# Per-head q, k and v projections moved to split float32r products, with the operand buffers re-laid in SBUF and the uses of the wide banks renumbered

A Trainium2 kernel in raw Bass, reviewed for correctness before it was run.

## The reference

~~~python
import jax, jax.numpy as jnp
from jax import lax
import numpy as np
D_MODEL = 1024
BATCH = 1
SEQ = 1024
DEPTH = 2
N_TOKEN_MIXERS = 2
N_MLSTM_LAYERS = (DEPTH + N_TOKEN_MIXERS - 1) // N_TOKEN_MIXERS
N_POOL_LAYERS = DEPTH // N_TOKEN_MIXERS
EXPAND = 2
E_A = EXPAND * D_MODEL
N_HEADS_A = 8
DV_A = E_A // N_HEADS_A
DK_A = DV_A // 2
CONV_K = 4
CHUNK = 128
A_IN_COLS = 3 * E_A + 2 * N_HEADS_A
E_B = EXPAND * D_MODEL
POOL_WINDOWS = (2, 4, 8, 16)
N_GROUPS_B = len(POOL_WINDOWS)
CG_B = E_B // N_GROUPS_B
B_IN_COLS = 2 * E_B
LN_EPS = 1e-5
DEEPNORM_ALPHA = (2.0 * DEPTH) ** 0.25
DEEPNORM_BETA = (8.0 * DEPTH) ** -0.25
kernel_name = "hybrid_mlstm_multiscale_pool_deepnorm"
def _layer_norm(x, g, b):
    xf = x.astype(jnp.float32)
    mu = xf.mean(-1, keepdims=True)
    var = jnp.square(xf - mu).mean(-1, keepdims=True)
    y = (xf - mu) * lax.rsqrt(var + LN_EPS) * g.astype(jnp.float32) + b.astype(jnp.float32)
    return y.astype(x.dtype)
def _causal_dwconv(u, w, b):
    y = lax.conv_general_dilated(
        u, w[:, None, :], window_strides=(1,), padding=[(CONV_K - 1, 0)],
        dimension_numbers=("NWC", "WIO", "NWC"), feature_group_count=u.shape[-1])
    return y + b
def _mlstm_chunkwise(q, k, v, log_i, log_f):
    B, S, H, DK = q.shape
    DV = v.shape[-1]
    NC = S // CHUNK
    def to_chunks(a):
        a = a.reshape((B, NC, CHUNK, H) + a.shape[3:])
        return jnp.moveaxis(jnp.moveaxis(a, 1, 0), 3, 2)
    qc, kc, vc = to_chunks(q), to_chunks(k), to_chunks(v)
    lic, lfc = to_chunks(log_i), to_chunks(log_f)
    causal = jnp.tril(jnp.ones((CHUNK, CHUNK), dtype=bool))
    def step(carry, inp):
        C, n, m = carry
        qq, kk, vv, li, lf = inp
        bcum = jnp.cumsum(lf, axis=-1)
        g = bcum + m[..., None]
        D = bcum[..., :, None] - bcum[..., None, :] + li[..., None, :]
        D = jnp.where(causal, D, -jnp.inf)
        m_t = jnp.maximum(g, D.max(-1))
        w_intra = jnp.exp(D - m_t[..., None])
        w_inter = jnp.exp(g - m_t)
        s = jnp.einsum("bhtd,bhsd->bhts", qq, kk) * w_intra
        num = (jnp.einsum("bhts,bhsv->bhtv", s, vv)
               + w_inter[..., None] * jnp.einsum("bhtd,bhdv->bhtv", qq, C))
        den = s.sum(-1) + w_inter * jnp.einsum("bhtd,bhd->bht", qq, n)
        h = num / jnp.maximum(jnp.abs(den), jnp.exp(-m_t))[..., None]
        bL = bcum[..., -1]
        a = bL[..., None] - bcum + li
        m_new = jnp.maximum(bL + m, a.max(-1))
        w_c = jnp.exp(bL + m - m_new)
        w_s = jnp.exp(a - m_new[..., None])
        C_new = w_c[..., None, None] * C + jnp.einsum("bhs,bhsd,bhsv->bhdv", w_s, kk, vv)
        n_new = w_c[..., None] * n + jnp.einsum("bhs,bhsd->bhd", w_s, kk)
        return (C_new, n_new, m_new), h
    init = (jnp.zeros((B, H, DK, DV), jnp.float32),
            jnp.zeros((B, H, DK), jnp.float32),
            jnp.zeros((B, H), jnp.float32))
    _, hc = lax.scan(step, init, (qc, kc, vc, lic, lfc))
    return jnp.moveaxis(hc, 2, 3).transpose(1, 0, 2, 3, 4).reshape(B, S, H, DV)
def _mlstm_branch(x, w_in, conv_w, conv_b, w_q, w_k, w_v, b_i, b_f, norm_g, skip, w_out):
    B, S, _ = x.shape
    H = N_HEADS_A
    proj = x @ w_in
    xm = proj[..., :E_A]
    z = proj[..., E_A:2 * E_A]
    o_pre = proj[..., 2 * E_A:3 * E_A]
    i_pre = (proj[..., 3 * E_A:3 * E_A + H] + b_i).astype(jnp.float32)
    f_pre = (proj[..., 3 * E_A + H:] + b_f).astype(jnp.float32)
    xc = jax.nn.silu(_causal_dwconv(xm, conv_w, conv_b))
    xch = xc.reshape(B, S, H, DV_A)
    xmh = xm.reshape(B, S, H, DV_A)
    q = jnp.einsum("bshc,hcd->bshd", xch, w_q).astype(jnp.float32) * (DK_A ** -0.5)
    k = jnp.einsum("bshc,hcd->bshd", xch, w_k).astype(jnp.float32)
    v = jnp.einsum("bshc,hcv->bshv", xmh, w_v).astype(jnp.float32)
    h = _mlstm_chunkwise(q, k, v, i_pre, jax.nn.log_sigmoid(f_pre))
    mu = h.mean(-1, keepdims=True)
    var = jnp.square(h - mu).mean(-1, keepdims=True)
    hn = ((h - mu) * lax.rsqrt(var + LN_EPS)).reshape(B, S, E_A) * norm_g.astype(jnp.float32)
    hb = (jax.nn.sigmoid(o_pre.astype(jnp.float32)) * hn).astype(x.dtype) + skip * xc
    return (hb * jax.nn.silu(z)) @ w_out
def _pool_branch(x, w_in, w_group, scale, w_out):
    B, S, _ = x.shape
    proj = x @ w_in
    u = proj[..., :E_B]
    z = proj[..., E_B:]
    uf = u.astype(jnp.float32)
    csum = jnp.cumsum(uf, axis=1)
    pos = jnp.arange(S)
    means = []
    for gi, win in enumerate(POOL_WINDOWS):
        cg = csum[..., gi * CG_B:(gi + 1) * CG_B]
        prev = jnp.pad(cg, ((0, 0), (win, 0), (0, 0)))[:, :S]
        cnt = jnp.minimum(pos + 1, win).astype(jnp.float32)[None, :, None]
        means.append((cg - prev) / cnt)
    pooled = (jnp.concatenate(means, axis=-1) - uf).astype(x.dtype)
    pooled = pooled.reshape(B, S, N_GROUPS_B, CG_B)
    mixed = jnp.einsum("bsgc,gcd->bsgd", pooled, w_group).reshape(B, S, E_B) * scale
    return (mixed * jax.nn.silu(z)) @ w_out
def setup_inputs(seed: int = 0) -> dict:
    key = jax.random.key(seed)
    ks = jax.random.split(key, 20)
    NA, NB, H = N_MLSTM_LAYERS, N_POOL_LAYERS, N_HEADS_A
    nrm = lambda k, shape, s: jax.random.normal(k, shape, jnp.float32) * s
    f_bias = jnp.broadcast_to(jnp.linspace(3.0, 6.0, H, dtype=jnp.float32), (NA, H))
    return {
        "x": nrm(ks[0], (BATCH, SEQ, D_MODEL), 1.0),
        "mlstm_w_in": nrm(ks[1], (NA, D_MODEL, A_IN_COLS), D_MODEL ** -0.5),
        "mlstm_conv_w": nrm(ks[2], (NA, CONV_K, E_A), CONV_K ** -0.5),
        "mlstm_conv_b": nrm(ks[3], (NA, E_A), 0.01),
        "mlstm_w_q": nrm(ks[4], (NA, H, DV_A, DK_A), DV_A ** -0.5),
        "mlstm_w_k": nrm(ks[5], (NA, H, DV_A, DK_A), DV_A ** -0.5),
        "mlstm_w_v": nrm(ks[6], (NA, H, DV_A, DV_A), DV_A ** -0.5),
        "mlstm_b_i": nrm(ks[7], (NA, H), 0.1),
        "mlstm_b_f": f_bias + nrm(ks[8], (NA, H), 0.1),
        "mlstm_norm_g": 1.0 + nrm(ks[9], (NA, E_A), 0.02),
        "mlstm_skip": 1.0 + nrm(ks[10], (NA, E_A), 0.02),
        "mlstm_w_out": nrm(ks[11], (NA, E_A, D_MODEL), (E_A ** -0.5) * DEEPNORM_BETA),
        "pool_w_in": nrm(ks[12], (NB, D_MODEL, B_IN_COLS), D_MODEL ** -0.5),
        "pool_w_group": nrm(ks[13], (NB, N_GROUPS_B, CG_B, CG_B), CG_B ** -0.5),
        "pool_scale": 1.0 + nrm(ks[14], (NB, E_B), 0.02),
        "pool_w_out": nrm(ks[15], (NB, E_B, D_MODEL), (E_B ** -0.5) * DEEPNORM_BETA),
        "post_ln_g": 1.0 + nrm(ks[16], (DEPTH, D_MODEL), 0.02),
        "post_ln_b": nrm(ks[17], (DEPTH, D_MODEL), 0.02),
    }
def reference(x, mlstm_w_in, mlstm_conv_w, mlstm_conv_b, mlstm_w_q, mlstm_w_k, mlstm_w_v,
              mlstm_b_i, mlstm_b_f, mlstm_norm_g, mlstm_skip, mlstm_w_out,
              pool_w_in, pool_w_group, pool_scale, pool_w_out, post_ln_g, post_ln_b):
    for i in range(DEPTH):
        j = i // N_TOKEN_MIXERS
        if i % N_TOKEN_MIXERS == 0:
            branch = _mlstm_branch(x, mlstm_w_in[j], mlstm_conv_w[j], mlstm_conv_b[j],
                                   mlstm_w_q[j], mlstm_w_k[j], mlstm_w_v[j],
                                   mlstm_b_i[j], mlstm_b_f[j], mlstm_norm_g[j],
                                   mlstm_skip[j], mlstm_w_out[j])
        else:
            branch = _pool_branch(x, pool_w_in[j], pool_w_group[j], pool_scale[j], pool_w_out[j])
        x = _layer_norm(DEEPNORM_ALPHA * x + branch, post_ln_g[i], post_ln_b[i])
    return x
_drawn_inputs = setup_inputs
def setup_inputs(seed=0):
    import zlib
    import numpy as np
    out = dict(_drawn_inputs(seed))
    spreads = {}
    factors = {'mlstm_conv_b': 8.0,
     'mlstm_b_i': 64.0,
     'mlstm_norm_g': 31.357,
     'mlstm_skip': 29.076,
     'pool_scale': 27.288}
    for name, (base, spread) in spreads.items():
        noise = np.random.default_rng([zlib.crc32(name.encode()), seed]).standard_normal(out[name].shape)
        drawn = base * np.exp(spread * noise) if base else spread * noise
        out[name] = __import__('jax').numpy.asarray(drawn.astype(out[name].dtype))
    for name, factor in factors.items():
        out[name] = (out[name] * factor).astype(out[name].dtype)
    return out
~~~

## The kernel before

This version passed the check below.

Parts that the change does not touch are left out, as marked.

~~~python
from contextlib import ExitStack
import numpy as np
import concourse.bass as bass
import concourse.mybir as mybir
from concourse.alu_op_type import AluOpType as ALU
ACT = mybir.ActivationFunctionType
F32 = mybir.dt.float32
F32R = mybir.dt.float32r
P = 128
S = 1024
D = 1024
E = 2048
HEADS = 8
DV = E // HEADS
DK = DV // 2
CONV = 4
CHUNK = 128
NC = S // CHUNK
KT = D // P
ET = E // P
HALF = 512
SLOT = 1024
WINDOWS = (2, 4, 8, 16)
GROUPS = len(WINDOWS)
CG = E // GROUPS
PAD = 16
HALO = CONV - 1
EPS = 1e-5
ALPHA = 4.0 ** 0.25
FAR = 1e30
USE_X = [*range(8), *range(11, 19)]
USE_PAR = (8, 9)
USE_GATES = (10, 19)
USE_HEAD0 = 20
USES_PER_HEAD = 40
USE_LAST_OUT = USES_PER_HEAD * HEADS
BRIDGE = [("T", 0), ("T", 1), *(("O", i) for i in range(4)), ("T", 2), ("T", 3), *(("O", i) for i in range(4, 12)),
          *(("X", i) for i in range(3)),
          ("O", 12), ("O", 13), *(("X", i) for i in range(3, 6)), ("O", 14), ("O", 15), ("X", 6), ("X", 7),
          ("U", 0), *(("X", i) for i in range(8, 11)), ("U", 1), *(("X", i) for i in range(11, 16))]
BRIDGE_T, BRIDGE_O, BRIDGE_X, BRIDGE_U = ([k for k, (kind, _) in enumerate(BRIDGE) if kind == which]
                                          for which in "TOXU")
USE_POOL = USE_LAST_OUT + len(BRIDGE) - 2
LAST_PROJECT = [(0, 0), (1, 0), (0, 1), (1, 1), *((t, n) for t in range(2, NC) for n in range(2))]
USES_PER_GROUP = 56
SLOTS_PER_HEAD = 8
SLOT_LAST_OUT = SLOTS_PER_HEAD * HEADS - 2
SLOT_POOL = SLOTS_PER_HEAD * HEADS
SLOTS_PER_GROUP = 14
FIRST = dict(xm=(0, 2), z=4, q=8, k=10, v=12, o=16, s_xm=0, s_z=2, s_o=4, slots=6)
LATER = dict(xm=(0, 6), hn=2, out=8, z=24, q=28, k=30, v=32, o=36, s_xm=0, s_out=2, s_z=4, s_o=6, slots=8)
G_U, G_Z, G_MIX, G_OUT = 0, (8, 16), (12, 36), (20, 40)
GS_U, GS_Z, GS_MIX, GS_OUT = 0, (4, 7), (6, 11), (9, 12)
COL_W, COL_B, COL_G, COL_SKIP = 0, 4 * ET, 5 * ET, 6 * ET
COL_SCALE, COL_LNG, COL_LNB = P, P + ET, P + ET + KT
COLS = COL_LNB + KT
ACT_LN, ACT_EI, ACT_ROWS = 5, 6 + NC, 7 + 2 * NC
VEC_M, VEC_PREV, VEC_ROWS = 5, 7, 8
VEC_START, VEC_FIRST, VEC_LATER = 12, 61, 59
VEC_BETWEEN, VEC_GROUP = 2, 20
SET_IDENT, SET_PAR, SET_GATES, CONST_SETS = 2, 3, 4, 14
POOL_SETS = 4 + 3 * GROUPS + sum(win - 1 for win in WINDOWS)
LATE = NC - 1
class Uses:
    def __init__(self, base, quarter):
        self.base, self.quarter = base, quarter
    def full(self, k):
        return self.base + (k + 1)
    def taken(self, k):
        return self.quarter + (k // 4 + 1)
START = Uses(0, 0)
BETWEEN = Uses(USE_LAST_OUT, USE_LAST_OUT // 4)
def head_uses(h):
    if isinstance(h, int) and h == 0:
        return Uses(USE_HEAD0, USE_HEAD0 // 4)
    return Uses(h * USES_PER_HEAD, h * (USES_PER_HEAD // 4))
def group_uses(g):
    return Uses(g * USES_PER_GROUP + USE_POOL, g * (USES_PER_GROUP // 4) + USE_POOL // 4)
def build(nc, x, w_in, conv_w, conv_b, w_q, w_k, w_v, b_i, b_f, norm_g, skip, w_out,
          p_in, p_group, p_scale, p_out, ln_g, ln_b, out):
    m_rows = nc.dram_tensor("m_rows", (HEADS, S), F32, kind="Internal").ap()
    wc_rows = nc.dram_tensor("wc_rows", (HEADS, NC), F32, kind="Internal").ap()
    with ExitStack() as ctx:
        def sb(name, shape, dt=F32, where=ctx):
            return where.enter_context(nc.sbuf_tensor(name, shape, dt))
        def pb(name, shape):
            return ctx.enter_context(nc.psum_tensor(name, shape, F32))
        def sem(name):
            return ctx.enter_context(nc.semaphore(name))
# ... lines 90 to 96 left out
        w_lo = sb("w_lo", [P, 2, SLOT], F32R)
        gate_t = sb("gate_t", [P, 2, HALF])
        ident = sb("ident", [P, P])
        cols = sb("cols", [P, COLS])
        stats = sb("stats", [P, NC, 6])
        mv = sb("mv", [P, NC, 2])
        nhalf = sb("nhalf", [P, NC])
        rstd = sb("rstd", [P, NC])
        small = sb("small", [P, 4, NC])
        ln_stats = sb("ln_stats", [P, 2, 6])
        with ExitStack() as gates:
            e_buf = sb("e_buf", [P, 2, S], where=gates)
            f_buf = sb("f_buf", [P, 2, S], where=gates)
        y_hi = sb("y_hi", [P, 2, S], F32R)
        y_lo = sb("y_lo", [P, 2, S], F32R)
        with ExitStack() as own:
            def sa(name, shape, dt=F32):
                return sb(name, shape, dt, own)
            xm = sa("xm", [P, 2, HALO + S])
            xc = sa("xc", [P, 2, S])
            tmp_a = sa("tmp_a", [P, S])
            tmp_c = sa("tmp_c", [P, S])
            qT = sa("qT", [P, S])
            kT = sa("kT", [P, S])
            w_qkv = sa("w_qkv", [P, SLOT])
            m_bc = sa("m_bc", [P, S])
            v_sb = sa("v_sb", [P, NC, DV + 1])
            num = sa("num", [P, NC, DV + 1])
            mask = sa("mask", [P, P])
            dist = sa("dist", [P, P])
            wgt = sa("wgt", [P, P])
            sT = sa("sT", [P, P])
            kw = sa("kw", [P, P])
            state = sa("state", [P, DV + 1])
            gcol = sa("gcol", [P, NC, 4, HEADS])
            wc_bc = sa("wc_bc", [P, HEADS * NC])
            bias = sa("bias", [P, 1])
        with ExitStack() as own:
            def sB(name, shape, dt=F32):
                return sb(name, shape, dt, own)
            with ExitStack() as ahead:
                x_new = sb("x_new", [P, 4, HALF], where=ahead)
            with ExitStack() as behind:
                g_bc = sb("g_bc", [P, D], where=behind)
                b_bc = sb("b_bc", [P, D], where=behind)
            p_hi = sB("p_hi", [P, 4, S], F32R)
            p_lo = sB("p_lo", [P, 4, S], F32R)
# ... lines 144 to 163 left out
        HI, LF = slice(0, HEADS), slice(32, 32 + HEADS)
# ... lines 165 to 184 left out
        lo_ready = sem("lo_ready")
        wide_full = sem("wide_full")
        wide_taken = [sem(f"wide_taken{b}") for b in range(4)]
        xt_hi = sem("xt_hi")
        gate_act = sem("gate_act")
        gate_vec = sem("gate_vec")
        rows_out = sem("rows_out")
        m_in = sem("m_in")
        wc_in = sem("wc_in")
        qkv_in = sem("qkv_in")
        vec_step = sem("vec_step")
        conv_ready = sem("conv_ready")
        conv_tanh = sem("conv_tanh")
        z_tanh = sem("z_tanh")
        o_used = sem("o_used")
        xc_ready = sem("xc_ready")
        y_sum = sem("y_sum")
        y_rounded = sem("y_rounded")
        y_ready = sem("y_ready")
        dist_ready = sem("dist_ready")
        wgt_ready = sem("wgt_ready")
        s_full = sem("s_full")
        s_taken = sem("s_taken")
        num_full = sem("num_full")
        intra_taken = sem("intra_taken")
        state_ready = sem("state_ready")
        var_ready = sem("var_ready")
        rstd_ready = sem("rstd_ready")
        hn_ready = sem("hn_ready")
# ... lines 214 to 233 left out
        def link(eng, ins, s, value):
            ins.then_inc(s, 1)
            eng.wait_ge(s, value)
        def link_taken(eng, ins, uses, k):
            link(eng, ins, wide_taken[k % 4], uses.taken(k))
        def wait_taken(eng, uses, k):
            eng.wait_ge(wide_taken[k % 4], uses.taken(k))
        def bank(k):
            return wide[:, k % 4, :]
        def half(n):
            return slice(n * HALF, (n + 1) * HALF)
        def tile(t):
            return slice(t * P, (t + 1) * P)
        def col(i):
            return cols[:, bass.ds(i, 1)]
        def slot_base(h):
            return 0 if isinstance(h, int) and h == 0 else h * SLOTS_PER_HEAD - 2
        @block.sync
        def _(sp):
# ... lines 253 to 281 left out
            def load_qkv(h):
                for i, (w, n) in enumerate(((w_q, DK), (w_k, DK), (w_v, DV))):
                    sp.dma_start(w_qkv[:, i * 2 * DK:i * 2 * DK + 2 * n].rearrange("p (k n) -> p k n", k=2),
                                 w[bass.ds(h, 1), :, :].rearrange("o (k p) n -> p (o k) n", p=P)).then_inc(qkv_in, 16)
            load_slot(0, None, in_cols(w_in, 0))
            load_x(1)
            load_slot(1, None, in_cols(w_in, P))
            load_qkv(0)
            for j in range(2):
                load_slot(2 + j, j, in_cols(w_in, E + j * P))
            sp.wait_ge(gate_vec, VEC_M)
            sp.dma_start(m_rows, m_row).then_inc(rows_out, 16)
            sp.wait_ge(gate_act, ACT_EI)
            sp.dma_start(wc_rows, w_chunk).then_inc(rows_out, 16)
            sp.wait_ge(rows_out, 32)
            sp.dma_start(wc_bc[:, :], wc_rows.rearrange("h c -> (h c)").partition_broadcast(P)).then_inc(wc_in, 16)
            sp.dma_start(m_bc[:, :], m_rows[0, :].partition_broadcast(P)).then_inc(m_in, 16)
            for j in range(2):
                load_slot(4 + j, j, in_cols(w_in, 2 * E + j * P))
            with sp.Fori(1, HEADS) as h:
                s0 = slot_base(h)
                for j in range(2):
                    load_slot(s0 + j, j, in_cols(w_in, h * DV + j * P))
                sp.wait_ge(wide_full, head_uses(h).full(LATER["v"] + 3 - USES_PER_HEAD))
                load_qkv(h)
                for n in range(2):
                    load_slot(s0 + 2 + n, n, out_rows(w_out, h * DV - DV, n))
                for j in range(2):
                    load_slot(s0 + 4 + j, j, in_cols(w_in, h * DV + (E + j * P)))
                sp.wait_ge(dist_ready, h * NC)
                sp.dma_start(m_bc[:, :], m_rows[bass.ds(h, 1), :].rearrange("o t -> (o t)")
                             .partition_broadcast(P)).then_inc(m_in, 16)
                for j in range(2):
                    load_slot(s0 + 6 + j, j, in_cols(w_in, h * DV + (2 * E + j * P)))
            for n in range(2):
                load_slot(SLOT_LAST_OUT + n, n, out_rows(w_out, (HEADS - 1) * DV, n))
            sp.wait_ge(wide_full, BETWEEN.full(BRIDGE_T[-1]))
            sp.dma_start(g_first, ln_g[0, :].partition_broadcast(P)).then_inc(gb_in, 16)
            sp.dma_start(b_first[:, :], ln_b[0, :].partition_broadcast(P)).then_inc(gb_in, 16)
# ... lines 321 to 340 left out
            group_loads(GROUPS - 1, True)
            sp.wait_ge(wide_full, group_uses(GROUPS - 1).full(G_MIX[1] + 3))
            sp.dma_start(g_bc[:, :], ln_g[1, :].partition_broadcast(P)).then_inc(gb_in, 16)
            sp.dma_start(b_bc[:, :], ln_b[1, :].partition_broadcast(P)).then_inc(gb_in, 16)
# ... lines 345 to 352 left out
        def _(pool):
            sets = [
# ... lines 355 to 366 left out
                lambda: pool.memset(small[:, :, :], 0.0),
                lambda: pool.memset(v_sb[:, :, DV:DV + 1], 1.0),
                lambda: pool.memset(xm[:, :, 0:HALO], 0.0),
                lambda: pool.memset(nhalf[:, :], -0.5),
            ]
            assert len(sets) == CONST_SETS
            for n, f in enumerate(sets):
                link(pool, f(), const_set, n + 1)
            def make_lo(s, k):
                pool.wait_ge(hi_ready, s + 1)
                link(pool, pool.tensor_tensor(w_lo[:, k % 2, :], w_raw[:, k % 2, :],
                                              w_hi[:, k % 2, :].bitcast(F32), ALU.subtract), lo_ready, s + 1)
            def power(ready, done, n, dst, src, k):
                pool.wait_ge(ready, n)
                link(pool, pool.tensor_tensor(dst, src, nhalf[:, 0:k], ALU.pow), done, n)
            def head(h, at):
                s0 = slot_base(h)
                for k in range(2, at["slots"]):
                    make_lo(s0 + k, k)
                for f in range(2):
                    part = slice(4 * f, 4 * f + 4)
                    power(var_ready, rstd_ready, h * 2 + (f + 1), rstd[:, part], small[:, 3, part], 4)
                    make_lo(s0 + (at["slots"] + f), f)
            def deviation(t, n):
                pool.wait_ge(ln_squares, n + t + 1)
                link(pool, pool.tensor_scalar(small[:, 3, t:t + 1], small[:, 3, t:t + 1], 1.0 / D, EPS,
                                              ALU.mult, ALU.add), ln_var, n + t + 1)
                link(pool, pool.tensor_tensor(rstd[:, t:t + 1], small[:, 3, t:t + 1], nhalf[:, 0:1], ALU.pow),
                     ln_rstd, n + t + 1)
            make_lo(0, 0)
            make_lo(1, 1)
            head(0, FIRST)
            with pool.Fori(1, HEADS) as h:
                head(h, LATER)
            sets = [lambda part=part: pool.memset(part, 0.0)
                    for part in (u_buf[:, :, 0:PAD], win_a[:, 0:PAD], win_b[:, 0:PAD], flag[:, :])]
            for g, win in enumerate(WINDOWS):
                at = g * PAD
                for part, value in ((flag[:, g * GROUPS:g * GROUPS + g + 1], 1.0), (inv_win[:, g:g + 1], 1.0 / win),
                                    (head_fix[:, at:at + PAD], 1.0),
                                    *((head_fix[:, at + t:at + t + 1], win / (t + 1)) for t in range(win - 1))):
                    sets.append(lambda part=part, value=value: pool.memset(part, value))
            assert len(sets) == POOL_SETS
            def low_even(ns):
# ... lines 411 to 416 left out
            for t in range(6):
                deviation(t, 0)
                if t == 1:
                    pool.wait_ge(wide_full, BETWEEN.full(BRIDGE_T[-1]))
                if t >= 1:
                    for f in sets[(t - 1) * 9:t * 9]:
# ... lines 423 to 455 left out
        def _(act):
# ... lines 457 to 459 left out
            def take(uses, k, dst, scale=1.0):
                act.wait_ge(wide_full, uses.full(k))
                link_taken(act, act.activation(dst, bank(k), ACT.Copy, scale=scale), uses, k)
            def round_x(m):
                for n in range(KT * m, KT * m + KT):
                    k = USE_X[n]
                    act.wait_ge(wide_full, k + 1)
                    link(act, act.activation(x_hi[:, n % KT, half(m)], bank(k), ACT.Copy), xt_hi, n + 1)
            n = [0]
# ... lines 469 to 471 left out
            def gate_rows(m):
                k = USE_GATES[m]
                act.wait_ge(wide_full, k + 1)
                gate(act.activation(i_row[:, half(m)], wide[HI, k % 4, :], ACT.Identity, bias=bias[HI, :]))
                link_taken(act, act.activation(f_row[:, half(m)], wide[LF, k % 4, :], ACT.Identity,
# ... lines 477 to 503 left out
            def round_y(n, m, src):
                link(act, act.activation(y_hi[:, m % 2, half(m // 2)], src, ACT.Copy), y_rounded, n)
            def prev_y(h, ms):
                for m in ms:
                    act.wait_ge(y_sum, h * 4 + (m + 1))
                    round_y(h * 4 + (m + 1), m, tmp_c[:, half(m % 2)])
            def head(h, at, first):
                uses, s0 = head_uses(h), slot_base(h)
                for j in range(2):
                    for n in range(2):
                        k = at["xm"][j] + n
                        take(uses, k, xm[:, j, HALO + n * HALF:HALO + (n + 1) * HALF])
                        if j == 0 and n == 1:
                            make_hi(s0 + 2, 0)
                            if not first:
                                prev_y(h - 1, range(3))
                        if j == 1 and n == 0 and not first:
                            prev_y(h - 1, range(3, 4))
                make_hi(s0 + 3, 1)
                if first:
                    gate_exponents()
                def conv_gate(j):
                    act.wait_ge(conv_ready, h * 2 + (j + 1))
                    link(act, act.activation(tmp_c[:, :], tmp_a[:, :], ACT.Tanh), conv_tanh, h * 2 + (j + 1))
                conv_gate(0)
                if not first:
                    for n in range(2):
                        act.wait_ge(wide_full, uses.full(at["out"] + NC * (n + 1) - 1))
                        make_hi(s0 + (4 + n), n)
                conv_gate(1)
                for m in range(4):
                    k = at["z"] + m
                    act.wait_ge(wide_full, uses.full(k))
                    if m >= 2:
                        wait_taken(act, uses, k - 2)
                    link(act, act.activation(gate_t[:, m % 2, :], bank(k), ACT.Tanh, scale=0.5),
                         z_tanh, h * 4 + (m + 1))
                    if m % 2:
                        make_hi(s0 + (at["s_o"] + m // 2), m // 2)
                for n in range(2):
                    take(uses, at["q"] + n, qT[:, half(n)], DK ** -0.5)
                for n in range(2):
                    take(uses, at["k"] + n, kT[:, half(n)])
                for n in range(4):
                    k = at["v"] + n
                    act.wait_ge(wide_full, uses.full(k))
                    link_taken(act, act.activation(v_sb[:, 2 * n:2 * n + 2, 0:DV],
                                                   bank(k).rearrange("p (t d) -> p t d", t=2), ACT.Copy), uses, k)
                def decay(c):
                    act.wait_ge(dist_ready, h * NC + (c + 1))
                    link(act, act.activation(wgt[:, :], dist[:, :], ACT.Exp, scale=-1.0),
                         wgt_ready, h * NC + (c + 1))
                decay(0)
                for c in range(NC):
                    if c + 1 < NC:
                        decay(c + 1)
                    act.wait_ge(num_full, h * NC + (c + 1))
                    link(act, act.activation(num[:, c, :], ps_intra[:, 0:DV + 1], ACT.Copy),
                         intra_taken, h * NC + (c + 1))
                    if c % 2:
                        m = c // 2
                        k = at["o"] + m
                        act.wait_ge(wide_full, uses.full(k))
                        if m >= 2:
                            act.wait_ge(o_used, h * 4 + (m - 1))
                        link_taken(act, act.activation(gate_t[:, m % 2, :], bank(k), ACT.Tanh, scale=0.5), uses, k)
                        if m % 2:
                            make_hi(s0 + (at["slots"] + m // 2), m // 2)
# ... lines 572 to 579 left out
            def form_x(n):
                k, t = BRIDGE_X[n], n % KT
                if n >= 4:
                    act.wait_ge(x1_lo[0], (n - 4) // 2 + 1)
                act.wait_ge(wide_full, BETWEEN.full(k))
                link_taken(act, act.activation(x_new[:, n % 4, :], bank(k), ACT.Identity,
                                               scale=cols[:, COL_LNG + t:COL_LNG + t + 1],
# ... lines 587 to 601 left out
            next_input(range(3, 6))
            act.wait_ge(wide_full, BETWEEN.full(BRIDGE_O[-1]))
            make_hi(SLOT_POOL, 0)
            next_input(range(6, 7))
# ... lines 606 to 609 left out
            def group(g, first, last):
# ... lines 611 to 620 left out
                def z_gate(p):
                    for m in range(4):
                        k = G_Z[p] + m
                        act.wait_ge(wide_full, uses.full(k))
                        if m >= 2:
                            wait_taken(act, uses, k - 2)
# ... lines 627 to 632 left out
                def mixed(p):
                    for m in range(4):
                        if m == 3:
                            act.wait_ge(wide_full, uses.full(G_MIX[p] + m))
                            next_hi(GS_MIX[p])
                        wait_taken(act, uses, G_MIX[p] + m)
                        round_y(g * 8 + (4 * HEADS + 4 * p + m + 1), m, y_t[:, m % 2, :])
                def projected(p):
                    for n in range(2):
                        act.wait_ge(wide_full, uses.full(G_OUT[p] + NC * (n + 1) - 1))
                        next_hi(GS_OUT[p] + n)
                if first:
# ... lines 645 to 678 left out
        def _(dve):
            base, steps = [0], [0]
            def step(ins, wait=True):
                steps[0] += 1
                ins.then_inc(vec_step, 1)
                if wait:
                    dve.wait_ge(vec_step, base[0] + steps[0])
            def part(start, count, f):
                base[0], steps[0] = start, 0
                f()
                assert steps[0] == count, (steps[0], count)
            def residual(uses, k, t, n):
                dve.wait_ge(wide_full, uses.full(k))
                link_taken(dve, dve.tensor_tensor(acc[:, t, half(n)], bank(k), acc[:, t, half(n)], ALU.add), uses, k)
            def start():
# ... lines 694 to 700 left out
                low_x(0)
                dve.wait_ge(wide_full, USE_PAR[1] + 1)
                link_taken(dve, dve.tensor_copy(cols[:, 0:P], bank(USE_PAR[0])[:, 0:P]), START, USE_PAR[0])
                link_taken(dve, dve.tensor_copy(cols[:, P:COLS], bank(USE_PAR[1])[:, 0:COLS - P]), START, USE_PAR[1])
# ... lines 705 to 733 left out
            def gated_output(h, uses, at, ms=range(4)):
                def summed(m):
                    k, j, n = at[m], m % 2, m // 2
                    dve.wait_ge(wide_full, uses.full(k))
                    link_taken(dve, dve.scalar_tensor_tensor(
                        out=tmp_c[:, half(m % 2)], in0=bank(k), scalar=col(h * 2 + (COL_G + j)),
# ... lines 740 to 751 left out
            def head(h, at, first, last=False):
                uses = head_uses(h)
                def conv(j):
                    def tap(i):
                        if i == 0:
                            for n in range(2):
                                wait_taken(dve, uses, at["xm"][j] + n)
                            step(dve.tensor_scalar(tmp_a[:, :], xm[:, j, HALO:HALO + S],
                                                   col(h * 2 + (COL_W + 3 * ET + j)), col(h * 2 + (COL_B + j)),
# ... lines 761 to 777 left out
                if first:
                    for f in work:
                        f()
                else:
                    gated_output(h - 1, uses, [at["hn"] + m for m in range(4)])
                    for n in range(2):
                        for t in range(NC):
                            residual(uses, at["out"] + n * NC + t, t, n)
                            if t % 2 and len(work) > 2:
                                work.pop(0)()
                    for f in work:
                        f()
                for m in range(4):
                    k, j, n = at["z"] + m, m // 2, m % 2
                    dve.wait_ge(z_tanh, h * 4 + (m + 1))
                    link_taken(dve, dve.scalar_tensor_tensor(
                        out=e_buf[:, j, half(n)], in0=gate_t[:, m % 2, :], scalar=1.0, in1=bank(k),
                        op0=ALU.add, op1=ALU.mult), uses, k)
                    if n:
                        step(dve.scalar_tensor_tensor(out=f_buf[:, j, :], in0=xc[:, j, :],
                                                      scalar=col(h * 2 + (COL_SKIP + j)), in1=e_buf[:, j, :],
                                                      op0=ALU.mult, op1=ALU.mult))
                step(dve.memset(state[:, :], 0.0))
                def gate_col(c, q):
                    return gcol[:, c, q, bass.ds(h, 1)]
                def distance(c):
                    link(dve, dve.scalar_tensor_tensor(out=dist[:, :], in0=m_bc[:, tile(c)], scalar=gate_col(c, 0),
                                                       in1=mask[:, :], op0=ALU.subtract, op1=ALU.add),
                         dist_ready, h * NC + (c + 1))
                def weighted(c):
                    dve.wait_ge(s_full, h * NC + (c + 1))
                    dve.wait_ge(wgt_ready, h * NC + (c + 1))
                    step(dve.tensor_tensor(sT[:, :], ps_s[:, 0:P], wgt[:, :], ALU.mult))
                    link(dve, dve.tensor_scalar(kw[:, :], ps_s[:, P:2 * P], gate_col(c, 3), None, ALU.mult),
                         s_taken, h * NC + (c + 1))
                def scales(f):
                    part = slice(4 * f, 4 * f + 4)
                    big, r, r2, var = (small[:, i, part] for i in range(4))
                    step(dve.scalar_tensor_tensor(out=big, in0=num[:, part, DV], scalar=-1.0,
                                                  in1=gcol[:, part, 2, bass.ds(h, 1)].rearrange("p c o -> p (c o)"),
                                                  op0=ALU.mult, op1=ALU.max), wait=False)
                    for c in range(4 * f, 4 * f + 4):
                        step(dve.bn_aggr(mv[:, c, :], stats[:, c, :]), wait=c == 4 * f + 3)
                    step(dve.tensor_tensor(big, num[:, part, DV], big, ALU.max))
                    step(dve.reciprocal(r, big))
# ... lines 823 to 880 left out
            def residual_sum(uses, k, t, n):
                dve.wait_ge(wide_full, uses.full(k))
                link_taken(dve, dve.scalar_tensor_tensor(out=acc[:, t, half(n)], in0=bank(k), scalar=1.0,
                                                         in1=acc[:, t, half(n)], op0=ALU.mult, op1=ALU.add,
# ... lines 885 to 888 left out
            def between():
# ... lines 890 to 898 left out
                def form_x(n):
                    k, t = BRIDGE_X[n], n % KT
                    dve.wait_ge(wide_full, BETWEEN.full(k))
                    link_taken(dve, dve.tensor_scalar(x_new[:, n % 4, :], bank(k), cols[:, COL_LNG + t:COL_LNG + t + 1],
                                                      cols[:, COL_LNB + t:COL_LNB + t + 1], ALU.mult, ALU.add),
# ... lines 904 to 933 left out
            def group(g, first, last):
# ... lines 935 to 971 left out
                def mixed(p):
                    for m in range(5):
                        if m < 4:
                            k = G_MIX[p] + m
                            dve.wait_ge(wide_full, uses.full(k))
                            link_taken(dve, dve.scalar_tensor_tensor(
                                out=y_t[:, m % 2, :], in0=bank(k), scalar=col(g * 4 + (COL_SCALE + 2 * p + m % 2)),
# ... lines 979 to 1013 left out
        def _(pe):
            def free(uses, k):
                if uses is not START or k >= 4:
                    pe.wait_ge(wide_taken[k % 4], uses.taken(k - 4))
            def split(dst, a, b, first, last):
                pe.matmul(dst, a[0], b[0], start=first, stop=False)
                pe.matmul(dst, a[0], b[1], start=False, stop=False)
                return pe.matmul(dst, a[1], b[0], start=False, stop=last)
            def in_product(uses, k, n, w, between=None):
                free(uses, k)
                for t in range(KT):
                    mm = split(bank(k), [v[:, tile(t)] for v in w], [v[:, t, half(n)] for v in (x_hi, x_lo)],
                               t == 0, t == KT - 1)
                    if t == KT - 1:
                        mm.then_inc(wide_full, 1)
                    if between and t % 4 == 3:
                        between()
            def slot(s0, k):
                pe.wait_ge(lo_ready, s0 + (k + 1))
                return w_hi[:, k % 2, :], w_lo[:, k % 2, :]
            def in_slot(uses, s0, ks, k, between=None):
                w = slot(s0, ks)
                for n in range(2):
                    in_product(uses, k + n, n, w, between)
            def out_product(uses, k, w, t):
                free(uses, k)
                for j in range(2):
                    mm = split(bank(k), [v[:, j, tile(t)] for v in (y_hi, y_lo)],
                               [v[:, half(j)] for v in w], j == 0, j == 1)
                mm.then_inc(wide_full, 1)
            def wait_y(n, t):
                if t % 4 == 0:
# ... lines 1046 to 1061 left out
            def turn(uses, k, srcs):
                free(uses, k)
                for i, src in enumerate(srcs):
                    mm = pe.transpose(bank(k)[:, tile(i)], src, ident[:, :])
                mm.then_inc(wide_full, 1)
            def x_turns(m):
                pe.wait_ge(x_in[m], 16 * 4)
# ... lines 1069 to 1086 left out
            def head(h, at, first):
                uses, s0 = head_uses(h), slot_base(h)
                in_slot(uses, s0, 0, at["xm"][0])
                if not first:
                    turn_hn(h - 1, uses, [at["hn"] + m for m in range(4)])
                in_slot(uses, s0, 1, at["xm"][1])
                if not first:
                    project(uses, at["out"], s0, at["s_out"], h * 4 - 4)
                for j in range(2):
                    in_slot(uses, s0, at["s_z"] + j, at["z"] + 2 * j)
                if first:
                    pe.wait_ge(gate_act, ACT_ROWS)
                    for c in range(NC):
                        mm = pe.transpose((ps_intra, ps_inter)[c // 4][:, tile(c % 4)], rows[:, tile(c)], ident[:, :])
                    mm.then_inc(rows_full, 1)
                pe.wait_ge(qkv_in, h * 48 + 48)
                pe.wait_ge(xc_ready, h * 2 + 2)
                for i, part in enumerate(("q", "k")):
                    for n in range(2):
                        k = at[part] + n
                        free(uses, k)
                        for j in range(2):
                            w = (2 * i + j) * DK
                            mm = pe.matmul(bank(k), w_qkv[:, w:w + DK], xc[:, j, half(n)], start=j == 0, stop=j == 1)
                        mm.then_inc(wide_full, 1)
                for n in range(4):
                    k = at["v"] + n
                    free(uses, k)
                    for i in range(2):
                        for j in range(2):
                            w = 4 * DK + j * DV
                            at_t = HALO + (2 * n + i) * P
                            mm = pe.matmul(bank(k)[:, i * DV:(i + 1) * DV], xm[:, j, at_t:at_t + P],
                                           w_qkv[:, w:w + DV], start=j == 0, stop=j == 1)
                    mm.then_inc(wide_full, 1)
                def scores(c):
                    pe.transpose(ps_s[:, P:2 * P], kT[:, tile(c)], ident[:, :])
                    pe.matmul(ps_s[:, 0:P], kT[:, tile(c)], qT[:, tile(c)], start=True, stop=True).then_inc(s_full, 1)
                def outputs(c):
                    if c == 0:
                        for n in range(4):
                            wait_taken(pe, uses, at["v"] + n)
                    pe.wait_ge(s_taken, h * NC + (c + 1))
                    if not (first and c == 0):
                        pe.wait_ge(state_ready, h * NC + c)
                    pe.matmul(ps_intra[:, 0:DV + 1], sT[:, :], v_sb[:, c, :], start=True, stop=True)
                    pe.matmul(ps_inter[:, 0:DV + 1], qT[:, tile(c)], state[:, :], start=True, stop=True)
                    pe.matmul(ps_state[:, 0:DV + 1], kw[:, :], v_sb[:, c, :], start=True, stop=True).then_inc(num_full, 1)
                for n in range(2):
                    wait_taken(pe, uses, at["k"] + n)
                scores(0)
                chunk = [0]
                def core():
                    c = chunk[0]
# ... lines 1141 to 1171 left out
            def group(g, first, last):
# ... lines 1173 to 1181 left out
                def z_and_mix(p):
# ... lines 1183 to 1189 left out
                    for m in range(4):
                        n, j, k = m // 2, m % 2, G_MIX[p] + m
                        free(uses, k)
                        for t in range(4):
                            at = t * 2 * P + j * P
                            mm = split(bank(k), [v[:, at:at + P] for v in w],
                                       [v[:, t, half(n)] for v in (p_hi, p_lo)], t == 0, t == 3)
                        mm.then_inc(wide_full, 1)
                z_and_mix(0)
                z_and_mix(1)
# ... lines 1200 to 1204 left out
_INS = ("x", "mlstm_w_in", "mlstm_conv_w", "mlstm_conv_b", "mlstm_w_q", "mlstm_w_k", "mlstm_w_v", "mlstm_b_i",
        "mlstm_b_f", "mlstm_norm_g", "mlstm_skip", "mlstm_w_out", "pool_w_in", "pool_w_group", "pool_scale",
        "pool_w_out", "post_ln_g", "post_ln_b")
_KEEP_LAYER_AXIS = ("mlstm_conv_b", "mlstm_b_i", "mlstm_b_f", "mlstm_norm_g", "mlstm_skip", "pool_scale",
                    "post_ln_g", "post_ln_b")
def kernel(**inputs):
# ... lines 1211 to 1214 left out
    for name in _INS:
# ... lines 1216 to 1219 left out
        args.append(nc.dram_tensor(f"in_{name}", a.shape, F32, kind="ExternalInput").ap())
    out = nc.dram_tensor("out", (S, D), F32, kind="ExternalOutput").ap()
# ... lines 1222 to 1225 left out
~~~

## The change

The q, k and v projections of each mLSTM head ran as plain fp32 matmuls. They now run as three float32r products over high and low parts, as the other projections already do. ScalarE rounds the high parts of xc, xm and the qkv weights. VectorE and GpSimd subtract to get the low parts, which, together with the high parts of xc and xm, take over memory that is dead by then: xc, w_qkv, tmp_a/tmp_c and num. The v products are interleaved with k so that each half of xm can be split while PE is busy.

~~~diff
--- before.py
+++ after.py
@@ -46,18 +46,18 @@
 SLOTS_PER_HEAD = 8
 SLOT_LAST_OUT = SLOTS_PER_HEAD * HEADS - 2
 SLOT_POOL = SLOTS_PER_HEAD * HEADS
 SLOTS_PER_GROUP = 14
-FIRST = dict(xm=(0, 2), z=4, q=8, k=10, v=12, o=16, s_xm=0, s_z=2, s_o=4, slots=6)
-LATER = dict(xm=(0, 6), hn=2, out=8, z=24, q=28, k=30, v=32, o=36, s_xm=0, s_out=2, s_z=4, s_o=6, slots=8)
+FIRST = dict(xm=(0, 2), z=4, q=8, k=12, v=(10, 11, 14, 15), o=16, s_xm=0, s_z=2, s_o=4, slots=6)
+LATER = dict(xm=(0, 6), hn=2, out=8, z=24, q=28, k=32, v=(30, 31, 34, 35), o=36, s_xm=0, s_out=2, s_z=4, s_o=6, slots=8)
 G_U, G_Z, G_MIX, G_OUT = 0, (8, 16), (12, 36), (20, 40)
 GS_U, GS_Z, GS_MIX, GS_OUT = 0, (4, 7), (6, 11), (9, 12)
 COL_W, COL_B, COL_G, COL_SKIP = 0, 4 * ET, 5 * ET, 6 * ET
 COL_SCALE, COL_LNG, COL_LNB = P, P + ET, P + ET + KT
 COLS = COL_LNB + KT
 ACT_LN, ACT_EI, ACT_ROWS = 5, 6 + NC, 7 + 2 * NC
 VEC_M, VEC_PREV, VEC_ROWS = 5, 7, 8
-VEC_START, VEC_FIRST, VEC_LATER = 12, 61, 59
+VEC_START, VEC_FIRST, VEC_LATER = 12, 63, 61
 VEC_BETWEEN, VEC_GROUP = 2, 20
 SET_IDENT, SET_PAR, SET_GATES, CONST_SETS = 2, 3, 4, 14
 POOL_SETS = 4 + 3 * GROUPS + sum(win - 1 for win in WINDOWS)
 LATE = NC - 1
@@ -112,16 +112,26 @@
         with ExitStack() as own:
             def sa(name, shape, dt=F32):
                 return sb(name, shape, dt, own)
             xm = sa("xm", [P, 2, HALO + S])
-            xc = sa("xc", [P, 2, S])
-            tmp_a = sa("tmp_a", [P, S])
-            tmp_c = sa("tmp_c", [P, S])
+            with ExitStack() as whole:
+                xc = sb("xc", [P, 2, S], where=whole)
+            xc_lo = sa("xc_lo", [P, 2, S], F32R)
+            with ExitStack() as whole:
+                w_qkv = sb("w_qkv", [P, SLOT], where=whole)
+            qkv_lo = sa("qkv_lo", [P, SLOT], F32R)
+            qkv_hi = sa("qkv_hi", [P, SLOT], F32R)
+            with ExitStack() as conv:
+                tmp_a = sb("tmp_a", [P, S], where=conv)
+                tmp_c = sb("tmp_c", [P, S], where=conv)
+            xm_hi = sa("xm_hi", [P, 2, HALF], F32R)
+            xm_lo = sa("xm_lo", [P, 2, HALF], F32R)
             qT = sa("qT", [P, S])
             kT = sa("kT", [P, S])
-            w_qkv = sa("w_qkv", [P, SLOT])
             m_bc = sa("m_bc", [P, S])
             v_sb = sa("v_sb", [P, NC, DV + 1])
+            with ExitStack() as early:
+                xc_hi = sb("xc_hi", [P, 2, S], F32R, early)
             num = sa("num", [P, NC, DV + 1])
             mask = sa("mask", [P, P])
             dist = sa("dist", [P, P])
             wgt = sa("wgt", [P, P])
@@ -197,8 +207,14 @@
         conv_tanh = sem("conv_tanh")
         z_tanh = sem("z_tanh")
         o_used = sem("o_used")
         xc_ready = sem("xc_ready")
+        xc_high = sem("xc_high")
+        xc_low = sem("xc_low")
+        qkv_high = sem("qkv_high")
+        qkv_low = sem("qkv_low")
+        xm_high = sem("xm_high")
+        xm_low = sem("xm_low")
         y_sum = sem("y_sum")
         y_rounded = sem("y_rounded")
         y_ready = sem("y_ready")
         dist_ready = sem("dist_ready")
@@ -301,9 +317,9 @@
             with sp.Fori(1, HEADS) as h:
                 s0 = slot_base(h)
                 for j in range(2):
                     load_slot(s0 + j, j, in_cols(w_in, h * DV + j * P))
-                sp.wait_ge(wide_full, head_uses(h).full(LATER["v"] + 3 - USES_PER_HEAD))
+                sp.wait_ge(wide_full, head_uses(h).full(LATER["v"][3] - USES_PER_HEAD))
                 load_qkv(h)
                 for n in range(2):
                     load_slot(s0 + 2 + n, n, out_rows(w_out, h * DV - DV, n))
                 for j in range(2):
@@ -382,12 +398,19 @@
             def head(h, at):
                 s0 = slot_base(h)
                 for k in range(2, at["slots"]):
                     make_lo(s0 + k, k)
-                for f in range(2):
+                    if k == 3:
+                        pool.wait_ge(qkv_high, h + 1)
+                        link(pool, pool.tensor_tensor(qkv_lo[:, :], w_qkv[:, :], qkv_hi[:, :].bitcast(F32),
+                                                      ALU.subtract), qkv_low, h + 1)
+                def powers(f):
                     part = slice(4 * f, 4 * f + 4)
                     power(var_ready, rstd_ready, h * 2 + (f + 1), rstd[:, part], small[:, 3, part], 4)
+                powers(0)
+                for f in range(2):
                     make_lo(s0 + (at["slots"] + f), f)
+                powers(1)
             def deviation(t, n):
                 pool.wait_ge(ln_squares, n + t + 1)
                 link(pool, pool.tensor_scalar(small[:, 3, t:t + 1], small[:, 3, t:t + 1], 1.0 / D, EPS,
                                               ALU.mult, ALU.add), ln_var, n + t + 1)
@@ -519,10 +542,24 @@
                                 prev_y(h - 1, range(3))
                         if j == 1 and n == 0 and not first:
                             prev_y(h - 1, range(3, 4))
                 make_hi(s0 + 3, 1)
+                act.wait_ge(qkv_in, h * 48 + 48)
+                link(act, act.activation(qkv_hi[:, :], w_qkv[:, :], ACT.Copy), qkv_high, h + 1)
                 if first:
                     gate_exponents()
+                    act.wait_ge(rows_out, 32)
+                def round_xc(j):
+                    act.wait_ge(xc_ready, h * 2 + (j + 1))
+                    link(act, act.activation(xc_hi[:, j, :], xc[:, j, :], ACT.Copy), xc_high, h * 2 + (j + 1))
+                def round_xm(n):
+                    link(act, act.activation(xm_hi[:, :, :], xm[:, :, HALO + n * HALF:HALO + (n + 1) * HALF],
+                                             ACT.Copy), xm_high, h * 2 + (n + 1))
+                def take_v(n):
+                    k = at["v"][n]
+                    act.wait_ge(wide_full, uses.full(k))
+                    link_taken(act, act.activation(v_sb[:, 2 * n:2 * n + 2, 0:DV],
+                                                   bank(k).rearrange("p (t d) -> p t d", t=2), ACT.Copy), uses, k)
                 def conv_gate(j):
                     act.wait_ge(conv_ready, h * 2 + (j + 1))
                     link(act, act.activation(tmp_c[:, :], tmp_a[:, :], ACT.Tanh), conv_tanh, h * 2 + (j + 1))
                 conv_gate(0)
@@ -539,17 +576,21 @@
                     link(act, act.activation(gate_t[:, m % 2, :], bank(k), ACT.Tanh, scale=0.5),
                          z_tanh, h * 4 + (m + 1))
                     if m % 2:
                         make_hi(s0 + (at["s_o"] + m // 2), m // 2)
+                    if m < 2:
+                        round_xc(m)
+                    elif m == 2:
+                        round_xm(0)
                 for n in range(2):
                     take(uses, at["q"] + n, qT[:, half(n)], DK ** -0.5)
                 for n in range(2):
+                    take_v(n)
+                round_xm(1)
+                for n in range(2):
                     take(uses, at["k"] + n, kT[:, half(n)])
-                for n in range(4):
-                    k = at["v"] + n
-                    act.wait_ge(wide_full, uses.full(k))
-                    link_taken(act, act.activation(v_sb[:, 2 * n:2 * n + 2, 0:DV],
-                                                   bank(k).rearrange("p (t d) -> p t d", t=2), ACT.Copy), uses, k)
+                for n in range(2, 4):
+                    take_v(n)
                 def decay(c):
                     act.wait_ge(dist_ready, h * NC + (c + 1))
                     link(act, act.activation(wgt[:, :], dist[:, :], ACT.Exp, scale=-1.0),
                          wgt_ready, h * NC + (c + 1))
@@ -793,12 +834,22 @@
                     link_taken(dve, dve.scalar_tensor_tensor(
                         out=e_buf[:, j, half(n)], in0=gate_t[:, m % 2, :], scalar=1.0, in1=bank(k),
                         op0=ALU.add, op1=ALU.mult), uses, k)
                     if n:
-                        step(dve.scalar_tensor_tensor(out=f_buf[:, j, :], in0=xc[:, j, :],
-                                                      scalar=col(h * 2 + (COL_SKIP + j)), in1=e_buf[:, j, :],
-                                                      op0=ALU.mult, op1=ALU.mult))
+                        step(dve.tensor_tensor(f_buf[:, j, :], f_buf[:, j, :], e_buf[:, j, :], ALU.mult))
+                    else:
+                        step(dve.tensor_scalar(f_buf[:, j, :], xc[:, j, :], col(h * 2 + (COL_SKIP + j)), None, ALU.mult))
+                        dve.wait_ge(xc_high, h * 2 + (j + 1))
+                        link(dve, dve.tensor_tensor(xc_lo[:, j, :], xc[:, j, :], xc_hi[:, j, :].bitcast(F32),
+                                                    ALU.subtract), xc_low, h * 2 + (j + 1))
+                def low_xm(n):
+                    dve.wait_ge(xm_high, h * 2 + (n + 1))
+                    link(dve, dve.tensor_tensor(xm_lo[:, :, :], xm[:, :, HALO + n * HALF:HALO + (n + 1) * HALF],
+                                                xm_hi[:, :, :].bitcast(F32), ALU.subtract),
+                         xm_low, h * 2 + (n + 1))
+                low_xm(0)
                 step(dve.memset(state[:, :], 0.0))
+                low_xm(1)
                 def gate_col(c, q):
                     return gcol[:, c, q, bass.ds(h, 1)]
                 def distance(c):
                     link(dve, dve.scalar_tensor_tensor(out=dist[:, :], in0=m_bc[:, tile(c)], scalar=gate_col(c, 0),
@@ -1098,35 +1149,40 @@
                     pe.wait_ge(gate_act, ACT_ROWS)
                     for c in range(NC):
                         mm = pe.transpose((ps_intra, ps_inter)[c // 4][:, tile(c % 4)], rows[:, tile(c)], ident[:, :])
                     mm.then_inc(rows_full, 1)
-                pe.wait_ge(qkv_in, h * 48 + 48)
-                pe.wait_ge(xc_ready, h * 2 + 2)
-                for i, part in enumerate(("q", "k")):
+                def query_or_key(k, w):
                     for n in range(2):
-                        k = at[part] + n
+                        free(uses, k + n)
+                        for j in range(2):
+                            at_w = slice(w + j * DK, w + (j + 1) * DK)
+                            mm = split(bank(k + n), [v[:, at_w] for v in (qkv_hi, qkv_lo)],
+                                       [v[:, j, half(n)] for v in (xc_hi, xc_lo)], j == 0, j == 1)
+                        mm.then_inc(wide_full, 1)
+                def values(m):
+                    pe.wait_ge(xm_low, h * 2 + (m + 1))
+                    for k in at["v"][2 * m:2 * m + 2]:
                         free(uses, k)
-                        for j in range(2):
-                            w = (2 * i + j) * DK
-                            mm = pe.matmul(bank(k), w_qkv[:, w:w + DK], xc[:, j, half(n)], start=j == 0, stop=j == 1)
+                        for i in range(2):
+                            t = 2 * (at["v"].index(k) % 2) + i
+                            for j in range(2):
+                                w = 4 * DK + j * DV
+                                mm = split(bank(k)[:, i * DV:(i + 1) * DV], [v[:, j, tile(t)] for v in (xm_hi, xm_lo)],
+                                           [v[:, w:w + DV] for v in (qkv_hi, qkv_lo)], j == 0, j == 1)
                         mm.then_inc(wide_full, 1)
-                for n in range(4):
-                    k = at["v"] + n
-                    free(uses, k)
-                    for i in range(2):
-                        for j in range(2):
-                            w = 4 * DK + j * DV
-                            at_t = HALO + (2 * n + i) * P
-                            mm = pe.matmul(bank(k)[:, i * DV:(i + 1) * DV], xm[:, j, at_t:at_t + P],
-                                           w_qkv[:, w:w + DV], start=j == 0, stop=j == 1)
-                    mm.then_inc(wide_full, 1)
+                pe.wait_ge(qkv_low, h + 1)
+                pe.wait_ge(xc_low, h * 2 + 2)
+                query_or_key(at["q"], 0)
+                values(0)
+                query_or_key(at["k"], 2 * DK)
+                values(1)
                 def scores(c):
                     pe.transpose(ps_s[:, P:2 * P], kT[:, tile(c)], ident[:, :])
                     pe.matmul(ps_s[:, 0:P], kT[:, tile(c)], qT[:, tile(c)], start=True, stop=True).then_inc(s_full, 1)
                 def outputs(c):
                     if c == 0:
                         for n in range(4):
-                            wait_taken(pe, uses, at["v"] + n)
+                            wait_taken(pe, uses, at["v"][n])
                     pe.wait_ge(s_taken, h * NC + (c + 1))
                     if not (first and c == 0):
                         pe.wait_ge(state_ready, h * NC + c)
                     pe.matmul(ps_intra[:, 0:DV + 1], sT[:, :], v_sb[:, c, :], start=True, stop=True)
~~~

## The check

The check is the build for the chip, then a run in the instruction-level simulator with its race detector on. The run must end, and the outputs must be finite and agree with the reference within bounds. The ways it can end:

A. it passes
B. a data race: two accesses to the same memory (SBUF, PSUM or DRAM) that nothing orders, a PSUM bank conflict among them
C. a semaphore race: a wait that different increments can meet, or an increment or clear that is not ordered with a wait and can change what the wait sees
D. deadlock or hang: instructions wait on each other for ever, whether the build finds the cycle, the simulator stops, or the run times out
E. NaN or inf turns up in an output or on the way
F. wrong values: finite, but they differ from the reference by more than the check allows
G. a read of memory that was never written or still holds another tile's data, or an access out of bounds
H. the build refuses the kernel: no space, an operand or instruction that the hardware rules do not allow, or a check of the builder such as low-precision accumulation
I. the chip stops the program with an error

## The review, before the run

**Bank uses.** PE issues q 8,9, v 10,11, k 12,13, v 14,15 in the first head, and 28..35 in the same order later. This matches `FIRST`, `LATER` and ScalarE's order of takes, so `wide_taken` rises in order on each bank. The SP guard `head_uses(h).full(LATER["v"][3] - USES_PER_HEAD)` is 36 for h=1. Head 0 gives 20+15+1 = 36. Later heads give 40h-4 on both sides. Safe.

**Step counts.** The z loop now steps four times instead of two, so 61→63 and 59→61 are right.

**qkv.** The DMA fill is followed by `qkv_high`, the in-place GpSimd subtract, `qkv_low`, PE, and the `wide_full` guard of the next load. Safe.

**xc and xc_lo in place.** The skip product reads xc first. VectorE then waits `xc_high` and overwrites xc. PE waits `xc_low`. Safe.

**xc_hi over num.** xc_hi is 8192 bytes of num's 8224. In later heads ScalarE has waited for a z use, which PE issues after `turn_hn`. The next num write waits `num_full`. In head 0 the new `act.wait_ge(rows_out, 32)` covers the DMA reads. It would not cover PE's transposes of `rows` if those also lie in num; that definition is not shown.

**xm_hi/xm_lo over tmp_a/tmp_c.** `round_xc(1)` waits for the second `xc_ready` before `round_xm(0)`. `round_xm(1)` follows takes of both first v banks, so PE has finished with the first half. Safe inside a head.

**Deadlock.** GpSimd blocks on `qkv_high` after low slot 3. ScalarE needs only `qkv_in` and that slot's high part, and SP loads qkv before slots 2 and 3. `rows_out` needs `gate_act` at 14, which `gate_exponents` has already passed. Moving `powers(1)` behind both `make_lo` calls closes no visible cycle.

**Operands and numerics.** The weight offsets 0, 256 and 512, the tiles 0..3 within each xm half, and the start/stop flags are right. The dropped lo·lo term matches the other projections.

**Space.** Visible tensors plus the inferred x_hi, x_lo, acc, w_raw and w_hi come to about 211.4 kB. The Trainium skill's SBUF page leaves about 213 kB (208 KiB) after descriptor scratch. Tight, but it fits.

**Least trusted: the reordered layout against the pool-phase buffers.** The second `own` block reuses the same base. There p_hi and p_lo cover bytes 0..32768.

- Before, tmp_c lay at 20504..24600, wholly under p_lo.
- Now xm (8216), xc (8192), w_qkv, qkv_hi and tmp_a (4096 each) precede it, so tmp_c spans 28696..32792.
- The three halo columns on each xm row push its last 24 bytes, columns 1018..1023, past p_lo into the next pool buffer.

tmp_c is still live in the bridge. After the last hn turn, `summed(3)` writes `tmp_c[:, half(1)]`, and ScalarE's `round_y` then reads it.

GpSimd clears pool buffers after `pool.wait_ge(wide_full, BETWEEN.full(BRIDGE_T[-1]))`, starting with `u_buf[:, :, 0:PAD]`. SP loads `b_first` after the same wait. That wait proves PE finished the turn, not that tmp_c was written and consumed. `deviation(1)` needs only O0..O3, which PE issues before that turn.

If the buffer after p_lo is u_buf, win_a, win_b, flag, inv_win, head_fix or b_first, nothing visible orders that write against tmp_c. Previously the same 24 bytes fell on kT, dead by then. A buffer first written in `group` would be harmless. The order of those allocations is not shown.

Chances: A 0.32, B 0.54, C 0.01, D 0.03, E 0.01, F 0.03, G 0.01, H 0.04, I 0.01.

Forecast: B.

## The result

The version failed with a data race.

~~~text
RaceCondition: Single-core race (core 0)
WRITE(tmp_c) without proper synchronization with prior op WRITE(u_buf) which is Pool instruction #112, but this WRITE is only synchronized with Pool instructions through #109.
Prior Instruction I-508 :  PL Memset wait:S[wide_full]>=328 out=[dt.float32@u_buf_set:[[2080, 128], [1040, 2], [1, 16]]] mode=Const constant=0  update:S[pool_set]++1
Current Instruction I-3747 : DVE TensorScalarPtr wait:S[wide_full]>=328 out=[dt.float32@tmp_c_set+512:[[1024, 128], [1, 512]]] in=[dt.float32@wide_set+1536:[[2048, 128], [1, 512]], dt.float32@cols_set+95:[[160, 128], [1, 1]], dt.float32@e_buf_set+1536:[[2048, 128], [1, 512]]] op0=AluOpType.mult reverse0=False op1=AluOpType.mult reverse1=False apply_transpose=False is_tensor_scalar_addr=False is_scalar_tensor_tensor=True is_tensor_tensor_scan=False negate_second_output=False  update:S[wide_taken3]++1
~~~

## The repair

A later version passed the same check. Against the failing version:

~~~diff
--- before.py
+++ after.py
@@ -110,27 +110,27 @@
         y_hi = sb("y_hi", [P, 2, S], F32R)
         y_lo = sb("y_lo", [P, 2, S], F32R)
         with ExitStack() as own:
             def sa(name, shape, dt=F32):
                 return sb(name, shape, dt, own)
             xm = sa("xm", [P, 2, HALO + S])
             with ExitStack() as whole:
                 xc = sb("xc", [P, 2, S], where=whole)
             xc_lo = sa("xc_lo", [P, 2, S], F32R)
-            with ExitStack() as whole:
-                w_qkv = sb("w_qkv", [P, SLOT], where=whole)
-            qkv_lo = sa("qkv_lo", [P, SLOT], F32R)
-            qkv_hi = sa("qkv_hi", [P, SLOT], F32R)
             with ExitStack() as conv:
                 tmp_a = sb("tmp_a", [P, S], where=conv)
                 tmp_c = sb("tmp_c", [P, S], where=conv)
             xm_hi = sa("xm_hi", [P, 2, HALF], F32R)
             xm_lo = sa("xm_lo", [P, 2, HALF], F32R)
+            with ExitStack() as whole:
+                w_qkv = sb("w_qkv", [P, SLOT], where=whole)
+            qkv_lo = sa("qkv_lo", [P, SLOT], F32R)
+            qkv_hi = sa("qkv_hi", [P, SLOT], F32R)
             qT = sa("qT", [P, S])
             kT = sa("kT", [P, S])
             m_bc = sa("m_bc", [P, S])
             v_sb = sa("v_sb", [P, NC, DV + 1])
             with ExitStack() as early:
                 xc_hi = sb("xc_hi", [P, 2, S], F32R, early)
             num = sa("num", [P, NC, DV + 1])
             mask = sa("mask", [P, P])
             dist = sa("dist", [P, P])
~~~

## Which parts matter

Each of these was run through the same check:

- only the part of the repair at lines 128 to 128 (from `qT = sa("qT", [P, S])`) of the failing version: was refused by the build ("ValueError: Tensor name 'w_qkv' already used (TensorDebugInfo(tensor_name='w_qkv', format='NC', shape=VecI64([128, 1024]))) /   line 1282, in kernel: build(nc, *args, out) /   line 129, in build: w_qkv = sb("w_qkv", [P, SLOT], where=whole)")

## Why

**The collision.** The tool names two writes. One is GpSimd's first pool-phase clear, `pool.memset(part, 0.0)` on `u_buf[:, :, 0:PAD]`; its pattern `[1040, 2], [1, 16]` is two rows of 16 pad columns. The other is VectorE's `summed(m)` write to `tmp_c[:, half(m % 2)]`.

The operands identify the trip:
- `cols_set+95` is COL_G (5·16 = 80) + 2·7 + 1, so head 7 and j = 1.
- `e_buf_set+1536` is j = 1 and n = 1, so m = 3.
- `wide_set+1536` is bank 3.
- The wait of 328 is 320 + 7 + 1, so bridge use 7, which is `("T", 3)`, the last turn.

GpSimd waits for the same number: `pool.wait_ge(wide_full, BETWEEN.full(BRIDGE_T[-1]))` is also 328. One PE increment meets both waits, and nothing orders one after the other. The tool says VectorE is synchronized with Pool only through #109, while the clear is #112.

**Why they share bytes.** The second `own` block starts where the first did. Its p_hi and p_lo take 16384 bytes each and end at 32768. Packed without gaps, the changed first block runs:
- xm 0..8216
- xc and xc_lo ..16408
- w_qkv and qkv_lo ..20504
- qkv_hi ..24600
- tmp_a ..28696
- tmp_c ..32792

The last 24 bytes of tmp_c, columns 1018..1023, lie past p_lo. The message shows that u_buf is there.

Before the change tmp_c was at 20504..24600, entirely under p_lo, and kT covered the crossing. PE's last read of kT precedes use 328, so the same wait was enough. The change moved a buffer that is still live in the bridge into a place whose guard proves that PE's work up to the last turn has finished, not that tmp_c is done with.

ScalarE's `round_y` read of that half is exposed too. It comes after `summed(3)`, and the visible GpSimd wait does not cover it.

**The repair.** It moves w_qkv, qkv_lo and qkv_hi behind xm_lo. tmp_a is then at 16408..20504 and tmp_c at 20504..24600, its old place. qkv_hi now spans 28696..32792 and takes the crossing.

qkv_hi's last PE reads are in `values(1)` of head 7, which ends at use 315, before the bridge. `wide_full` ≥ 328 therefore covers them. GpSimd's own read of qkv_hi comes earlier still: the PE products that the wait covers themselves wait for `qkv_low`.

The moved block has the same size, so qT and everything after it keep their offsets. This removes the overlap, so it cures the fault and does not just quiet the checker. Every line of the repair belongs to this one move.

**The part run.** Adding the three tensors before qT without deleting the old ones was refused, because the name w_qkv was already used. That says nothing about the race; it shows only that the insertion needs the deletion.

**Not settled.** The allocation line of u_buf and the allocator's alignment are not printed, so the figure of 24 bytes assumes no padding. Making GpSimd wait for the last `y_ready` as well, which VectorE raises after its last read of tmp_c, would be another way to order the accesses; not run.

## On a chip

It could do harm on a chip. The Trainium skill's architecture page says that engines run in parallel and are ordered only by semaphores, and the code has none here. If the clear lands between VectorE's write and ScalarE's read of tmp_c, it zeroes products for the last tokens of head 7; if VectorE's write lands after the clear, tmp_c data is left in u_buf's pad; which happens, and whether timing hides it, no run above shows.

## The review in hindsight

The review was right, in letter and in place. The deciding step was to lay both `own` blocks out in bytes and find "tmp_c spans 28696..32792" against p_lo's end at 32768. It then asked whether tmp_c was dead at that point, and found that `summed(3)` still writes it in the bridge.

The second step was to read what the GpSimd wait proves: "That wait proves PE finished the turn, not that tmp_c was written and consumed." The message bears this out, since both instructions carry the same wait of 328. The review also named the `u_buf[:, :, 0:PAD]` clear as the first candidate.

It kept the forecast conditional, because the allocation after p_lo was not printed. That caution was fair, and no real flaw shows.

## What to carry to other kernels

When tensors in a scope are reordered and a later scope reuses the same base, lay both scopes out in bytes and look at every overlap, including a buffer that straddles a boundary by a few columns. For each new pairing, ask whether the earlier buffer is still written or read after the point that the later buffer's guard proves. Two engines that wait for the same semaphore value can be released by the same increment; the shared wait orders neither after the other. If a straddle cannot be avoided, look for a buffer to put there whose reads and writes, on every engine and DMA, the existing guard already covers, and check each of them.
